# A change to a kernel

A Trainium2 kernel in Tile. Each change is traced through the code before it is run; then its result is given, and at the end why.

## The inputs

From the reference program:

~~~python
D_MODEL = 1024
BATCH = 1
SEQ = 256
DEPTH = 2
N_MIXERS = 2
SSM_EXPAND = 2
D_INNER = SSM_EXPAND * D_MODEL
HEAD_DIM = 64
N_SSM_HEADS = D_INNER // HEAD_DIM
N_GROUPS = 4
HEADS_PER_GROUP = N_SSM_HEADS // N_GROUPS
D_STATE = 128
SSM_CONV = 4
CONV_DIM = D_INNER + 2 * N_GROUPS * D_STATE
IN_PROJ_DIM = 2 * D_INNER + 2 * N_GROUPS * D_STATE + N_SSM_HEADS
CHUNK = 128
CF_KERNEL = 31
N_MEM = 256
XA_HEADS = 4
XA_HEAD_DIM = D_MODEL // XA_HEADS
D_FF = 2816
FFN_CONV = 3
EPS = 1e-6
kernel_name = "hybrid_ssd_conformer_memxattn_convffn"
_first_inputs = setup_inputs
_narrow_inputs = setup_inputs
~~~

The reference program's inputs, by name, type and shape:

~~~text
x: float32 [1, 256, 1024]
mem: float32 [1, 256, 1024]
norm_g: float32 [2, 6, 1024]
ssm_in_w: float32 [1, 1024, 5152]
ssm_conv_w: float32 [1, 4, 3072]
ssm_conv_b: float32 [1, 3072]
ssm_dt_bias: float32 [1, 32]
ssm_A_log: float32 [1, 32]
ssm_D: float32 [1, 32]
ssm_norm_g: float32 [1, 2048]
ssm_out_w: float32 [1, 2048, 1024]
cf_pw1_w: float32 [1, 1024, 2048]
cf_pw1_b: float32 [1, 2048]
cf_dw_w: float32 [1, 31, 1024]
cf_dw_b: float32 [1, 1024]
cf_ln_g: float32 [1, 1024]
cf_ln_b: float32 [1, 1024]
cf_pw2_w: float32 [1, 1024, 1024]
cf_pw2_b: float32 [1, 1024]
xa_mem_g: float32 [2, 1024]
xa_q_w: float32 [2, 1024, 1024]
xa_kv_w: float32 [2, 1024, 2048]
xa_o_w: float32 [2, 1024, 1024]
ffn_in_w: float32 [2, 1024, 5632]
ffn_conv_w: float32 [2, 3, 5632]
ffn_conv_b: float32 [2, 5632]
ffn_out_w: float32 [2, 2816, 1024]
~~~

## The kernel

This version passes the check below.

~~~python
from contextlib import ExitStack
import concourse.bass as bass
import concourse.tile as tile
from concourse import mybir
from concourse.masks import make_identity
from concourse._compat import with_exitstack
F32 = mybir.dt.float32
F32R = mybir.dt.float32r
BF16 = mybir.dt.bfloat16
AF = mybir.ActivationFunctionType
ALU = mybir.AluOpType
AX = mybir.AxisListType
PSUM = bass.MemoryType.PSUM
DRAM = bass.MemoryType.DRAM
P = 128
D = 1024
KT = D // P
T = 256
TT = T // P
DIN = 2048
NH = 32
HD = 64
G = 4
HG = 8
DS = 128
CK = 31
XH = 4
DFF = 2816
FT = DFF // P
EPS = 1e-6
U = 1024
_COLS = [
    ("sconv_w", 4 * 24), ("sconv_b", 24), ("snorm", 16), ("sD", 16),
    ("pw1_b", 16), ("dw_w", 8 * CK), ("dw_b", 8), ("ln_g", 8), ("ln_b", 8),
    ("fconv_w", 2 * 44 * 3), ("fconv_b", 2 * 44),
]
_OFF = {}
_n = 0
for _name, _w in _COLS:
    _OFF[_name] = _n
    _n += _w
NPP = _n
def _plan():
    p = [("B", i) for i in range(G)] + [("C", i) for i in range(G)]
    for i in range(16):
        p += [("xs", i), ("z", i)]
    def run(name, a, b):
        p.extend((name, i) for i in range(a, b))
    run("sout", 0, 16)
    run("k0", 0, 8)
    run("v0", 0, 8)
    run("q0", 0, 8)
    run("o0", 0, 8)
    run("k1", 0, 3)
    run("fi0", 0, 2 * FT)
    run("fo0", 0, FT)
    run("k1", 3, 6)
    run("k1", 6, 8)
    run("v1", 0, 2)
    run("pw1", 0, 16)
    run("v1", 2, 6)
    run("pw2", 0, 8)
    run("v1", 6, 8)
    run("q1", 0, 8)
    run("o1", 0, 8)
    run("fi1", 0, 2 * FT)
    run("fo1", 0, FT)
    return p
PLAN = _plan()
NU = len(PLAN)
NB = 6
NRAW = 4
PLAIN = ("pw1",)
AHEAD = 1
NPOOL = 12
PETAPS = {7: [NPOOL] + list(range(CK - 10, CK))}
NEAR = 6
HOLD = 4
@with_exitstack
def trunk_kernel(ctx: ExitStack, tc: tile.TileContext, x, mem, ws, wdt, pp, hp, gains, memg, pw2b, out):
    nc = tc.nc
    cpool = ctx.enter_context(tc.tile_pool(name="cpool", bufs=1))
    stream = ctx.enter_context(tc.tile_pool(name="stream", bufs=NB))
    big = ctx.enter_context(tc.tile_pool(name="big", bufs=6))
    gpool = ctx.enter_context(tc.tile_pool(name="gpool", bufs=2))
    small = ctx.enter_context(tc.tile_pool(name="small", bufs=4))
    dram = ctx.enter_context(tc.tile_pool(name="dram", bufs=1, space=DRAM))
    ps_mm = ctx.enter_context(tc.tile_pool(name="ps_mm", bufs=4, space=PSUM))
    ps_acc = ctx.enter_context(tc.tile_pool(name="ps_acc", bufs=4, space=PSUM))
    def pmm(name):
        return ps_mm.tile([P, 512], F32, tag="mm", name=name)
    def pacc(name):
        return ps_acc.tile([P, 512], F32, tag="acc", name=name)
    def big_r(name):
        return big.tile([P, 4096], F32R, tag="big", name=name)
    def big_f(name):
        return big.tile([P, 4096], F32, tag="big", name=name)
    xt = [cpool.tile([P, D], F32, tag=f"x{t}", name=f"x{t}") for t in range(TT)]
    nc.sync.dma_start(out=xt[0], in_=x[0:P, :])
    nhalf = cpool.tile([P, 8], F32, tag="nhalf", name="nhalf")
    nc.gpsimd.memset(nhalf, -0.5)
    gq = {}
    def load_gain(key, row, after=None):
        g_t = gpool.tile([P, D], F32, tag="gain", name=f"g_{key}")
        if after is not None:
            nc.gpsimd.tensor_copy(out=g_t[:, 0:1], in_=after)
        nc.sync.dma_start(out=g_t, in_=row.partition_broadcast(P))
        gq[key] = g_t
    load_gain("00", gains[0, 0])
    nc.sync.dma_start(out=xt[1], in_=x[P : 2 * P, :])
    wdt_t = stream.tile([P, U], F32, tag="raw", name="wdt_t", bufs=NRAW)[:, : KT * NH].rearrange("p (k c) -> p k c", k=KT)
    nc.sync.dma_start(out=wdt_t, in_=wdt)
    hp_t = cpool.tile([P, 2 * NH], F32, tag="hp", name="hp_t")
    nc.sync.dma_start(out=hp_t, in_=hp.partition_broadcast(P))
    ppt = cpool.tile([P, NPP], F32, tag="pp", name="ppt")
    nc.sync.dma_start(out=ppt, in_=pp)
    def col(name, i):
        o = _OFF[name] + i
        return ppt[:, o : o + 1]
    ident = cpool.tile([P, P], F32, tag="ident", name="ident")
    make_identity(nc, ident)
    tri = cpool.tile([P, P], F32, tag="tri", name="tri")
    nc.gpsimd.memset(tri, 1.0)
    nc.gpsimd.affine_select(out=tri, in_=tri, pattern=[[1, P]], compare_op=ALU.is_ge, fill=0.0, base=0, channel_multiplier=-1)
    trs = cpool.tile([P, P], F32, tag="trs", name="trs")
    nc.vector.tensor_scalar(out=trs, in0=tri, scalar1=-1.0, scalar2=1.0, op0=ALU.mult, op1=ALU.add)
    ones = cpool.tile([P, P], F32, tag="ones", name="ones")
    nc.vector.memset(ones, 1.0)
    mones = cpool.tile([P, P], F32, tag="mones", name="mones")
    nc.vector.memset(mones, 1.0 / D)
    junk = cpool.tile([P, D], BF16, tag="junk", name="junk")
    raws, halves = {}, {}
    state = {"raw": 0, "split": 0, "use": 0, "first": False, "behind": ()}
    def need_raw(i):
        while state["raw"] <= min(i, NU - 1):
            j = state["raw"]
            r = stream.tile([P, U], F32, tag="raw", name=f"raw{j}", bufs=NRAW)
            nc.sync.dma_start(out=r, in_=ws[j])
            raws[j] = r
            state["raw"] += 1
    def need_split(i):
        while state["split"] <= min(i, NU - 1):
            j = state["split"]
            need_raw(j)
            r = raws.pop(j)
            if PLAN[j][0] in PLAIN:
                halves[j] = (r,)
                state["split"] += 1
                continue
            hi = stream.tile([P, U], F32R, tag="hi", name=f"hi{j}")
            lo = stream.tile([P, U], F32R, tag="lo", name=f"lo{j}")
            with ExitStack() as es:
                for ins in state["behind"]:
                    es.enter_context(tc.issue_after(ins.ins))
                state["behind"] = ()
                if state["first"]:
                    es.enter_context(tc.high_priority())
                split_to(hi, lo, r)
            halves[j] = (hi, lo)
            state["split"] += 1
    kept = {}
    def keep(name, idx):
        kept[name, idx] = take(name, idx)
    def take(name, idx):
        if (name, idx) in kept:
            return kept.pop((name, idx))
        j = state["use"]
        assert PLAN[j] == (name, idx), (PLAN[j], name, idx)
        need_split(j + AHEAD)
        need_raw(j + AHEAD + NRAW)
        state["use"] += 1
        return halves.pop(j)
    def fm_plain(name, idx, act):
        ps = pmm(f"ps_{name}_{idx}")[:, :T]
        w = take(name, idx)[0].rearrange("p (k c) -> p k c", k=KT)
        for k in range(KT):
            nc.tensor.matmul(ps, lhsT=w[:, k], rhs=act[:, k], start=(k == 0), stop=(k == KT - 1))
        tick()
        return ps
    def fm_tile(hl_, act, o):
        hi, lo = (a.rearrange("p (k c) -> p k c", k=KT) for a in hl_)
        ah, al = act
        for k in range(KT):
            nc.tensor.matmul(o, lhsT=hi[:, k], rhs=al[:, k], start=(k == 0), stop=False)
            nc.tensor.matmul(o, lhsT=hi[:, k], rhs=ah[:, k], start=False, stop=False)
            nc.tensor.matmul(o, lhsT=lo[:, k], rhs=ah[:, k], start=False, stop=(k == KT - 1))
    def fm(name, idx, act):
        ps = pmm(f"ps_{name}_{idx}")[:, :T]
        fm_tile(take(name, idx), act, ps)
        tick()
        return ps
    def tm_part(hl_, k, act, accs, t, first, last, hs=(0, 1)):
        hi, lo = hl_
        ah, al = act
        tok = slice(t * P, (t + 1) * P)
        sa, sl = ah(k)[:, tok], al(k)[:, tok]
        for h in hs:
            o = accs[t][h]
            cs = slice(h * 512, (h + 1) * 512)
            nc.tensor.matmul(o, lhsT=sl, rhs=hi[:, cs], start=first, stop=False)
            nc.tensor.matmul(o, lhsT=sa, rhs=lo[:, cs], start=False, stop=False)
            nc.tensor.matmul(o, lhsT=sa, rhs=hi[:, cs], start=False, stop=last)
    def tm(name, n, act, done, hold=HOLD, hooks={}):
        accs = [[pacc(f"a_{name}_{t}_{h}") for h in range(2)] for t in range(TT)]
        for i in range(n - hold):
            if i in hooks:
                hooks[i]()
            u = take(name, i)
            for t in range(TT):
                tm_part(u, i, act, accs, t, i == 0, i == n - 1)
            tick()
        tail = []
        for t in range(TT):
            if t == 0:
                for i in range(n - hold, n):
                    tail.append(take(name, i))
                    tm_part(tail[i - n + hold], i, act, accs, t, i == 0, i == n - 1)
            else:
                for h in range(2):
                    for i in range(n - hold, n):
                        tm_part(tail[i - n + hold], i, act, accs, t, i == 0, i == n - 1, (h,))
                        if i % 2:
                            tick()
            done(t, accs[t])
    clock = {"now": 0, "made": 0}
    pending = []
    def later(n, fn, *args):
        clock["made"] += 1
        pending.append((clock["now"] + n, clock["made"], fn, args))
    def tick():
        clock["now"] += 1
        run_due(clock["now"])
    def run_due(until):
        while True:
            due = sorted(((e[0], e[1], e) for e in pending if e[0] <= until), key=lambda z: z[:2])
            if not due:
                return
            e = due[0][2]
            pending.remove(e)
            e[2](*e[3])
    def rsqrt_col(o, a):
        nc.gpsimd.tensor_tensor(out=o, in0=a, in1=nhalf[:, : a.shape[-1]], op=ALU.pow)
    def split_to(hi, lo, src):
        return (
            nc.scalar.copy(out=hi, in_=src),
            nc.vector.tensor_tensor(out=lo, in0=src, in1=hi, op=ALU.subtract),
        )
    def hl_views(tile_r):
        v = tile_r.rearrange("p (s k c) -> p s k c", s=2, k=KT)
        return v[:, 0], v[:, 1]
    def square_sum(src, name):
        ss = small.tile([P, 2], F32, tag="ss", name=f"ss_{name}")
        for h in range(2):
            nc.scalar.activation(out=junk[:, h * 512 : (h + 1) * 512], in_=src[h], func=AF.Square, scale=1.0 / 32.0, accum_out=ss[:, h : h + 1])
        return ss
    def halves_of(a):
        return [a[:, h * 512 : (h + 1) * 512] for h in range(2)]
    def mean_rsqrt(src, name, tag="rstd", bufs=4):
        ss = square_sum(halves_of(src), name)
        r = small.tile([P, 1], F32, tag=tag, name=f"r_{name}", bufs=bufs)
        nc.vector.tensor_scalar(out=r, in0=ss[:, 0:1], scalar1=ss[:, 1:2], scalar2=EPS, op0=ALU.add, op1=ALU.add)
        rsqrt_col(r, r)
        return r
    def norm(src, gain, name, xn=None):
        r = mean_rsqrt(src, name)
        if xn is None:
            xn = gpool.tile([P, D], F32, tag="xn", name=f"xn_{name}")
        for o, i, g in zip(halves_of(xn), halves_of(src), halves_of(gain)):
            nc.vector.scalar_tensor_tensor(out=o, in0=i, scalar=r, in1=g, op0=ALU.mult, op1=ALU.mult)
        return xn
    def turn(xn, hl_, t, name):
        tok = slice(t * P, (t + 1) * P)
        for h in range(2):
            pt = pmm(f"pt_{name}_{h}")
            for k in range(4):
                nc.tensor.transpose(out=pt[:, k * P : (k + 1) * P], in_=xn[:, h * 512 + k * P : h * 512 + (k + 1) * P], identity=ident)
            ksl = slice(4 * h, 4 * h + 4)
            if not isinstance(hl_, (tuple, list)):
                half = pt.rearrange("p (k c) -> p k c", k=4)
                last = (nc.scalar.copy(out=hl_[:, ksl, tok], in_=half),)
                continue
            last = split_to(hl_[0][:, ksl, tok], hl_[1][:, ksl, tok], pt.rearrange("p (k c) -> p k c", k=4))
        return last
    def post(t, f, gain, name, r1=None, bias=None):
        if bias is not None:
            for o, b in zip(f, halves_of(bias)):
                nc.vector.tensor_tensor(out=o, in0=o, in1=b, op=ALU.add)
        fg = gpool.tile([P, D], F32, tag="xn", name=f"fg_{name}_{t}")
        ss = square_sum(f, f"p{name}_{t}")
        for o, i, g in zip(halves_of(fg), f, halves_of(gain)):
            nc.vector.tensor_tensor(out=o, in0=i, in1=g, op=ALU.mult)
        r = small.tile([P, 1], F32, tag="rstd", name=f"pr_{name}_{t}")
        if r1 is None:
            nc.vector.tensor_scalar(out=r, in0=ss[:, 0:1], scalar1=ss[:, 1:2], scalar2=EPS, op0=ALU.add, op1=ALU.add)
            rsqrt_col(r, r)
        else:
            nc.vector.tensor_scalar(out=r, in0=ss[:, 0:1], scalar1=ss[:, 1:2], scalar2=r1, op0=ALU.add, op1=ALU.mult)
            nc.vector.tensor_scalar(out=r, in0=r, scalar1=r1, scalar2=EPS, op0=ALU.mult, op1=ALU.add)
            rsqrt_col(r, r)
            nc.vector.tensor_tensor(out=r, in0=r, in1=r1, op=ALU.mult)
        for o, xh in zip(halves_of(fg), halves_of(xt[t])):
            nc.vector.scalar_tensor_tensor(out=xh, in0=o, scalar=r, in1=xh, op0=ALU.mult, op1=ALU.add)
        return fg
    class Step:
        def __init__(self, name, gains_, attn=False, **kw):
            self.name, self.gains, self.kw, self.xn, self.attn, self.r = name, gains_, kw, [], attn, []
            self.r1 = kw.pop("r1", None)
        def done(self, t, accs):
            r1 = None if self.r1 is None else self.r1[:, t : t + 1]
            with tc.high_priority():
                xn = post(t, accs, gq[self.gains[0]], self.name, r1=r1, **self.kw)
                if self.attn:
                    for o, i, g in zip(halves_of(xn), halves_of(xt[t]), halves_of(gq[self.gains[1]])):
                        nc.vector.tensor_tensor(out=o, in0=i, in1=g, op=ALU.mult)
                else:
                    norm(xt[t], gq[self.gains[1]], f"{self.name}_{t}", xn)
                self.xn.append(xn)
            if self.attn:
                self.r.append(mean_rsqrt(xt[t], f"{self.name}_{t}", tag="ra", bufs=2))
        def start(self, fills, hl_):
            for f in fills[:1]:
                f()
            with tc.high_priority():
                turn(self.xn[0], hl_, 0, f"{self.name}_0")
            for f in fills[1:]:
                f()
            with tc.high_priority():
                state["behind"] = turn(self.xn[1], hl_, 1, f"{self.name}_1")
    hs = hl_views(big_r("hT_s"))
    xns = [norm(xt[t], gq["00"], f"s_{t}") for t in range(TT)]
    for t in range(TT):
        turn(xns[t], hs, t, f"s_{t}")
    def cut(tile_, *widths):
        o, got = 0, []
        for w in widths:
            got.append(tile_[:, o : o + w])
            o += w
        assert o <= 4096, o
        return got
    BT, CT, Btok, dtv, csn, dta, wend, tmpa, tmpb, tmpc, cv2, *sl1 = cut(
        big_f("sc1"), G * T, G * T, G * P, 64, 64, 64, 32, 64, 64, 64, T, *[P] * 6)
    BT, CT, Btok = (a.rearrange("p (g c) -> p g c", g=G) for a in (BT, CT, Btok))
    mt0, *xs_slots = cut(big_f("sc2"), 2560, *[T] * 6)
    mt1, *sl3 = cut(big_f("sc3"), 2560, *[T] * 6)
    mt_slots = [mt0, mt1]
    xd_slots = xs_slots[4:6] + sl3[0:1]
    sz_slots, cv_slots = sl3[1:4], sl3[4:6] + [cv2]
    xw_slots, prev_slots = sl1[0:3], sl1[3:6]
    dtr, csr = xs_slots[3][:NH], xs_slots[2][:64, :P]
    dth = stream.tile([P, U], F32R, tag="hi", name="dth").rearrange("p (k c) -> p k c", k=KT)
    dtl = stream.tile([P, U], F32R, tag="lo", name="dtl").rearrange("p (k c) -> p k c", k=KT)
    nc.vector.memset(dth.bitcast(F32), 0.0)
    nc.vector.memset(dtl.bitcast(F32), 0.0)
    split_to(dth[:, :, :NH], dtl[:, :, :NH], wdt_t)
    pdt = pmm("pdt")[:, :T]
    fm_tile((dth.rearrange("p k c -> p (k c)"), dtl.rearrange("p k c -> p (k c)")), hs, pdt)
    nc.scalar.copy(out=dtr, in_=pdt[:NH])
    aneg = hp_t[:, NH : 2 * NH]
    nc.scalar.activation(out=aneg, in_=aneg, func=AF.Exp)
    cs_d = dram.tile([64, P], F32, tag="cs_d", name="cs_d")
    def dt_turn():
        ptd = pmm("ptd")
        for c in range(2):
            nc.tensor.transpose(out=ptd[:, c * NH : (c + 1) * NH], in_=dtr[:, c * P : (c + 1) * P], identity=ident[:NH, :NH])
        two = lambda a: a.rearrange("p (c h) -> p c h", c=2)
        bias2 = hp_t[:, 0:NH].unsqueeze(1).broadcast_to([P, 2, NH])
        v = dtv
        nc.vector.tensor_tensor(out=two(v), in0=two(ptd[:, : 2 * NH]), in1=bias2, op=ALU.add)
        nc.vector.scalar_tensor_tensor(out=tmpa, in0=v, scalar=-1.0, in1=v, op0=ALU.mult, op1=ALU.min)
        nc.scalar.activation(out=tmpa, in_=tmpa, func=AF.Exp)
        nc.vector.tensor_scalar(out=tmpb, in0=tmpa, scalar1=2.0, scalar2=None, op0=ALU.add)
        nc.vector.reciprocal(out=tmpb, in_=tmpb)
        nc.vector.tensor_tensor(out=tmpa, in0=tmpa, in1=tmpb, op=ALU.mult)
        nc.vector.tensor_tensor(out=tmpb, in0=tmpa, in1=tmpa, op=ALU.mult)
        nc.vector.tensor_scalar(out=tmpc, in0=tmpb, scalar1=2.0 / 17.0, scalar2=None, op0=ALU.mult)
        for n in (15, 13, 11, 9, 7, 5, 3):
            nc.vector.scalar_tensor_tensor(out=tmpc, in0=tmpc, scalar=2.0 / n, in1=tmpb, op0=ALU.add, op1=ALU.mult)
        nc.vector.scalar_tensor_tensor(out=tmpc, in0=tmpc, scalar=2.0, in1=tmpa, op0=ALU.add, op1=ALU.mult)
        nc.vector.scalar_tensor_tensor(out=dtv, in0=v, scalar=0.0, in1=tmpc, op0=ALU.max, op1=ALU.add)
        nc.vector.scalar_tensor_tensor(out=two(dta), in0=two(dtv), scalar=-1.0, in1=aneg.unsqueeze(1).broadcast_to([P, 2, NH]), op0=ALU.mult, op1=ALU.mult)
    def dt_sums():
        pcs = pmm("pcs")
        nc.tensor.matmul(pcs[:64, 128:256], lhsT=dta, rhs=tri, start=True, stop=True)
        nc.tensor.matmul(pcs[:, 0:64], lhsT=tri, rhs=dta, start=True, stop=True)
        nc.tensor.matmul(pcs[:, 64:96], lhsT=trs, rhs=dta[:, 0:NH], start=True, stop=True)
        nc.vector.tensor_copy(out=csr, in_=pcs[:64, 128:256])
        nc.sync.dma_start(out=cs_d, in_=csr)
        nc.vector.tensor_copy(out=csn, in_=pcs[:, 0:64])
        nc.scalar.activation(out=wend, in_=pcs[:, 64:96], func=AF.Exp)
        nc.vector.tensor_tensor(out=wend, in0=wend, in1=dtv[:, 0:NH], op=ALU.mult)
    later(1, dt_turn)
    later(6, dt_sums)
    later(7, lambda: prep_load(0))
    later(9, lambda: prep(0))
    conv_n = [0]
    def conv4(ps, ct, out_ap):
        acc = cv_slots[conv_n[0] % 3]
        conv_n[0] += 1
        nc.scalar.activation(out=acc, in_=ps, func=AF.Identity, scale=col("sconv_w", 4 * ct + 3), bias=col("sconv_b", ct))
        for s in (1, 2, 3):
            nc.vector.scalar_tensor_tensor(out=acc[:, s:], in0=ps[:, : T - s], scalar=col("sconv_w", 4 * ct + 3 - s), in1=acc[:, s:], op0=ALU.mult, op1=ALU.add)
        nc.scalar.activation(out=out_ap, in_=acc, func=AF.Silu)
    grp = {}
    def prep_load(g):
        slot = mt_slots[g % 2]
        mts = []
        for c in range(2):
            mt = slot[:, c * 1024 : (c + 1) * 1024]
            nc.sync.dma_start(out=mt, in_=cs_d[c * NH + g * HG : c * NH + (g + 1) * HG, :].rearrange("h i -> (h i)").partition_broadcast(P))
            mts.append(mt.rearrange("p (h i) -> p h i", h=HG))
        E3 = slot[:, 2048:].rearrange("p (q i) -> p q i", q=4)
        src = cs_d[NH + g * HG : NH + (g + 1) * HG, :].rearrange("(q two) i -> two q i", two=2)
        for half in range(2):
            nc.sync.dma_start(out=E3[half * 64 : (half + 1) * 64], in_=src[half].partition_broadcast(64))
        grp[g] = (mts, E3)
    def prep(g):
        mts, E3 = grp[g]
        slot = mt_slots[g % 2]
        for c in range(2):
            for h in range(HG):
                j = c * NH + g * HG + h
                nc.vector.tensor_scalar(out=mts[c][:, h], in0=mts[c][:, h], scalar1=csn[:, j : j + 1], scalar2=0.0, op0=ALU.subtract, op1=ALU.min)
        nc.scalar.activation(out=slot, in_=slot, func=AF.Exp)
        pcb = pmm(f"pcb{g}")
        for c in range(2):
            cc = slice(c * P, (c + 1) * P)
            nc.tensor.matmul(pcb[:, cc], lhsT=BT[:, g, cc], rhs=CT[:, g, cc], start=True, stop=True)
        nc.tensor.transpose(out=pcb[:, T : T + P], in_=BT[:, g, :P], identity=ident)
        nc.scalar.copy(out=Btok[:, g], in_=pcb[:, T : T + P])
        cbm = small.tile([P, 2, P], F32, tag="w1", name=f"cbm{g}")
        nc.vector.tensor_tensor(out=cbm, in0=pcb[:, :T].rearrange("p (c i) -> p c i", c=2), in1=tri.unsqueeze(1).broadcast_to([P, 2, P]), op=ALU.mult)
        for c in range(2):
            nc.vector.tensor_tensor(out=mts[c], in0=mts[c], in1=cbm[:, c].unsqueeze(1).broadcast_to([P, HG, P]), op=ALU.mult)
    yg = [hl_views(big_r("yg0")), hl_views(big_r("yg1"))]
    def yh(k):
        return yg[k // 8][0][:, k % 8]
    def yl(k):
        return yg[k // 8][1][:, k % 8]
    sums = {}
    tiles = {}
    def x_turn(ft):
        xs, xd, xw = xs_slots[ft % 4], xd_slots[ft % 3], xw_slots[ft % 3]
        pt = (pmm if ft == 15 else pacc)(f"ptx{ft}")
        for c in range(2):
            nc.tensor.transpose(out=pt[:, c * P : (c + 1) * P], in_=xs[:, c * P : (c + 1) * P], identity=ident)
        he = lambda a: a.rearrange("p (h e) -> p h e", h=2)
        for c in range(2):
            h0 = c * NH + 2 * ft
            cc = slice(c * P, (c + 1) * P)
            nc.vector.tensor_tensor(out=he(xd[:, cc]), in0=he(pt[:, cc]), in1=dtv[:, h0 : h0 + 2].unsqueeze(2).broadcast_to([P, 2, HD]), op=ALU.mult)
        for h in range(2):
            hc_ = slice(h * HD, (h + 1) * HD)
            nc.scalar.activation(out=xw[:, hc_], in_=pt[:, hc_], func=AF.Copy, scale=wend[:, 2 * ft + h : 2 * ft + h + 1])
        tiles[ft] = pt
    def y_diag(ft):
        g, q = ft // 4, ft % 4
        xd, pt = xd_slots[ft % 3], tiles[ft]
        mts = grp[g][0]
        nc.tensor.matmul(pt[:, T : T + P], lhsT=Btok[:, g], rhs=xw_slots[ft % 3], start=True, stop=True)
        py = (pmm if ft >= 14 else pacc)(f"py{ft}")
        for hf in range(2):
            for c in range(2):
                nc.tensor.matmul(
                    py[hf * HD : (hf + 1) * HD, c * P : (c + 1) * P], lhsT=xd[:, c * P + hf * HD : c * P + (hf + 1) * HD],
                    rhs=mts[c][:, 2 * q + hf], start=True, stop=True)
        nc.scalar.copy(out=prev_slots[ft % 3], in_=pt[:, T : T + P])
        tiles[ft] = py
    def y_off(ft):
        g, q = ft // 4, ft % 4
        py, E3 = tiles.pop(ft), grp[g][1]
        nc.tensor.matmul(py[:, T : T + P], lhsT=prev_slots[ft % 3], rhs=CT[:, g, P:], start=True, stop=True)
        yt = small.tile([P, T], F32, tag="w1", name=f"yt{ft}")
        y2 = small.tile([P, P], F32, tag="w1", name=f"y2{ft}")
        nc.vector.scalar_tensor_tensor(out=yt, in0=xs_slots[ft % 4], scalar=col("sD", ft), in1=py[:, :T], op0=ALU.mult, op1=ALU.add)
        nc.vector.tensor_tensor(out=y2, in0=py[:, T : T + P], in1=E3[:, q], op=ALU.mult)
        nc.vector.tensor_tensor(out=yt[:, P:], in0=yt[:, P:], in1=y2, op=ALU.add)
        nc.vector.tensor_tensor(out=yt, in0=yt, in1=sz_slots[ft % 3], op=ALU.mult)
        sq = small.tile([P, T], F32, tag="w1" if ft else "mean", name=f"sq{ft}", bufs=None if ft else 1)
        nc.scalar.activation(out=sq, in_=yt, func=AF.Square)
        nc.scalar.activation(out=yh(ft), in_=yt, func=AF.Copy, scale=col("snorm", ft))
        nc.vector.scalar_tensor_tensor(out=yl(ft), in0=yt, scalar=col("snorm", ft), in1=yh(ft), op0=ALU.mult, op1=ALU.subtract)
        if ft == 0:
            sums["sq"] = sq
        else:
            nc.gpsimd.tensor_tensor(out=sums["sq"], in0=sums["sq"], in1=sq, op=ALU.add)
    for nm, dst, c0 in (("B", BT, 16), ("C", CT, 20)):
        for i in range(G):
            conv4(fm(nm, i, hs), c0 + i, dst[:, i])
    for ft in range(16):
        if ft % 4 == 0 and ft < 12:
            later(4, prep_load, ft // 4 + 1)
            later(6, prep, ft // 4 + 1)
        conv4(fm("xs", ft, hs), ft, xs_slots[ft % 4])
        later(1, x_turn, ft)
        later(3, y_diag, ft)
        later(4, y_off, ft)
        nc.scalar.activation(out=sz_slots[ft % 3], in_=fm("z", ft, hs), func=AF.Silu)
    load_gain("01", gains[0, 1], after=csn[:, 0:1])
    load_gain("02", gains[0, 2], after=csn[:, 0:1])
    r1 = small.tile([P, TT], F32, tag="r1", name="r1", bufs=1)
    def r1_done():
        psq = pmm("psq")
        for t in range(TT):
            nc.tensor.matmul(psq[:, t : t + 1], lhsT=sums["sq"][:, t * P : (t + 1) * P], rhs=ones[:, 0:1], start=True, stop=True)
        nc.vector.tensor_scalar(out=r1, in0=psq[:, :TT], scalar1=1.0 / DIN, scalar2=EPS, op0=ALU.mult, op1=ALU.add)
        rsqrt_col(r1, r1)
    later(6, r1_done)
    def load_mem(l, mv, after):
        gm = gpool.tile([P, D], F32, tag="mem", name=f"gm{l}", bufs=1)
        nc.gpsimd.tensor_copy(out=gm[:, 0:1], in_=after)
        nc.sync.dma_start(out=gm, in_=memg[l].partition_broadcast(P))
        for t in range(TT):
            m = gpool.tile([P, D], F32, tag="xn", name=f"mem{l}_{t}")
            nc.gpsimd.tensor_copy(out=m[:, 0:1], in_=after)
            nc.sync.dma_start(out=m, in_=mem[t * P : (t + 1) * P, :])
            later(2 + 2 * t, lambda t_, m_: later(2, turn, norm(m_, gm, f"m{l}_{t_}", m_), mv, t_, f"m{l}_{t_}"), t, m)
    def k_unit(l, i, mv, kv):
        split_to(kv[0][:, i], kv[1][:, i], fm(f"k{l}", i, mv))
    def v_views(l):
        v4 = big_r(f"v{l}").rearrange("p (s t c) -> p s t c", s=2, t=TT)
        return v4[:, 0], v4[:, 1]
    def v_chunk(l, i, mv, vv, between=None):
        ps = pmm(f"ps_v{l}_{i}")
        us = [[a.rearrange("p (k c) -> p k c", k=4) for a in take(f"v{l}", 2 * i + c)] for c in range(2)]
        for t in range(TT):
            tok = slice(t * P, (t + 1) * P)
            o = ps[:, t * T : (t + 1) * T]
            for k in range(KT):
                hi, lo = (a[:, k % 4] for a in us[k // 4])
                nc.tensor.matmul(o, lhsT=mv[1][:, k, tok], rhs=hi, start=(k == 0), stop=False)
                nc.tensor.matmul(o, lhsT=mv[0][:, k, tok], rhs=lo, start=False, stop=False)
                nc.tensor.matmul(o, lhsT=mv[0][:, k, tok], rhs=hi, start=False, stop=(k == KT - 1))
            tick()
            if t == 0 and between is not None:
                between()
        cs = slice(i * T, (i + 1) * T)
        split_to(vv[0][:, :, cs], vv[1][:, :, cs], ps.rearrange("p (t c) -> p t c", t=TT))
    mv0 = hl_views(big_r("memT0"))
    later(7, load_mem, 0, mv0, r1[:, 0:1])
    st_s = Step("s", ("01", "02"), attn=True, r1=r1)
    tm("sout", 16, (yh, yl), st_s.done)
    def attention(l, ha, rs, kv, vv, done, mid=None):
        qT = hl_views(big_r(f"qT{l}"))
        pvs = {}
        st = small.tile([P, XH, TT, 2], F32, tag="st", name=f"st{l}", bufs=1)
        rq = small.tile([P, 2, TT], F32, tag="rq", name=f"rq{l}", bufs=1)
        for t in range(TT):
            for s, f in ((0, 1.0 / 16.0), (1, -1.0 / 16.0)):
                nc.vector.tensor_scalar(out=rq[:, s, t : t + 1], in0=rs[t], scalar1=f, scalar2=None, op0=ALU.mult)
        late = {}
        def scores(h):
            ps = pmm(f"psc{l}_{h}")
            pv = pvs[h] = small.tile([P, TT, T], F32, tag="w2", name=f"pv{l}_{h}", bufs=3)
            for t in range(TT):
                o = ps[:, t * T : (t + 1) * T]
                tok = slice(t * P, (t + 1) * P)
                for k in range(2):
                    d = 2 * h + k
                    nc.tensor.matmul(o, lhsT=qT[1][:, d, tok], rhs=kv[0][:, d], start=(k == 0), stop=False)
                    nc.tensor.matmul(o, lhsT=qT[0][:, d, tok], rhs=kv[1][:, d], start=False, stop=False)
                    nc.tensor.matmul(o, lhsT=qT[0][:, d, tok], rhs=kv[0][:, d], start=False, stop=(k == 1))
            mx = st[:, h, :, 0]
            nc.vector.tensor_reduce(out=mx, in_=ps.rearrange("p (t c) -> p t c", t=TT), axis=AX.X, op=ALU.max)
            nc.vector.tensor_tensor(out=mx, in0=mx, in1=rq[:, 1], op=ALU.mult)
            for t in range(TT):
                nc.scalar.activation(out=pv[:, t], in_=ps[:, t * T : (t + 1) * T], func=AF.Exp, scale=rq[:, 0, t : t + 1], bias=st[:, h, t, 0:1], accum_out=st[:, h, t, 1:2])
            nc.vector.reciprocal(out=st[:, h, :, 1], in_=st[:, h, :, 1])
            for t in range(TT):
                nc.vector.tensor_scalar(out=pv[:, t], in0=pv[:, t], scalar1=st[:, h, t, 1:2], scalar2=None, op0=ALU.mult)
        def p_turn(h):
            if h == 0:
                late["p"] = big_r(f"ptr{l}").rearrange("p (h s m c) -> p h s m c", h=XH, s=2, m=2)
            ptv = late["p"]
            pt = pmm(f"ptp{l}_{h}")
            for m in range(2):
                for t in range(TT):
                    nc.tensor.transpose(out=pt[:, m * T + t * P : m * T + (t + 1) * P], in_=pvs[h][:, t, m * P : (m + 1) * P], identity=ident)
            split_to(ptv[:, h, 0], ptv[:, h, 1], pt.rearrange("p (m c) -> p m c", m=2))
        def values(h):
            if h == 0:
                late["o"] = hl_views(big_r(f"oT{l}"))
            oT, ptv = late["o"], late["p"]
            po = pmm(f"po{l}_{h}")
            for c in range(2):
                o = po[:, c * T : (c + 1) * T]
                cs = slice(h * T + c * P, h * T + (c + 1) * P)
                for m in range(2):
                    nc.tensor.matmul(o, lhsT=vv[0][:, m, cs], rhs=ptv[:, h, 1, m], start=(m == 0), stop=False)
                    nc.tensor.matmul(o, lhsT=vv[1][:, m, cs], rhs=ptv[:, h, 0, m], start=False, stop=False)
                    nc.tensor.matmul(o, lhsT=vv[0][:, m, cs], rhs=ptv[:, h, 0, m], start=False, stop=(m == 1))
            sl = slice(2 * h, 2 * h + 2)
            split_to(oT[0][:, sl], oT[1][:, sl], po.rearrange("p (k c) -> p k c", k=2))
        for i in range(KT):
            ps = fm(f"q{l}", i, ha)
            split_to(qT[0][:, i], qT[1][:, i], ps)
            if i % 2:
                later(1, scores, i // 2)
                later(3, p_turn, i // 2)
                later(4, values, i // 2)
        run_due(clock["now"])
        if mid is not None:
            mid()
        tm(f"o{l}", KT, (lambda k: late["o"][0][:, k], lambda k: late["o"][1][:, k]), done)
    def ffn(l, hf, done):
        hid = [hl_views(big_r(f"hid{l}_{i}")) for i in range(3)]
        for i in range(FT):
            acc = small.tile([P, 2, T], F32, tag="w2", name=f"facc{l}_{i}", bufs=3)
            for c in range(2):
                ct = l * 44 + c * FT + i
                u = fm(f"fi{l}", 2 * i + c, hf)
                nc.scalar.activation(out=acc[:, c], in_=u, func=AF.Identity, scale=col("fconv_w", 3 * ct + 2), bias=col("fconv_b", ct))
                for s in (1, 2):
                    nc.vector.scalar_tensor_tensor(out=acc[:, c, s:], in0=u[:, : T - s], scalar=col("fconv_w", 3 * ct + 2 - s), in1=acc[:, c, s:], op0=ALU.mult, op1=ALU.add)
            nc.scalar.activation(out=acc[:, 0], in_=acc[:, 0], func=AF.Silu)
            nc.vector.tensor_tensor(out=acc[:, 1], in0=acc[:, 0], in1=acc[:, 1], op=ALU.mult)
            split_to(hid[i // 8][0][:, i % 8], hid[i // 8][1][:, i % 8], acc[:, 1])
        tm(f"fo{l}", FT, (lambda k: hid[k // 8][0][:, k % 8], lambda k: hid[k // 8][1][:, k % 8]), done)
    ha0 = hl_views(big_r("hT_a0"))
    kv0 = hl_views(big_r("k0"))
    vv0 = v_views(0)
    st_s.start([lambda: [k_unit(0, i, mv0, kv0) for i in range(2)], lambda: [k_unit(0, i, mv0, kv0) for i in range(2, 8)], lambda: [v_chunk(0, i, mv0, vv0) for i in range(4)]], ha0)
    def gains_for(*keys):
        for k in keys:
            load_gain(k, gains[int(k[0]), int(k[1])])
    later(3, gains_for, "03", "04")
    st_a0 = Step("a0", ("03", "04"))
    mv1 = []
    def mem1():
        mv1.extend(hl_views(big_r("memT1")))
        load_mem(1, mv1, gq["04"][:, 0:1])
    attention(0, ha0, st_s.r, kv0, vv0, st_a0.done, mid=mem1)
    hf0 = hl_views(big_r("hT_f0"))
    kv1 = hl_views(big_r("k1"))
    st_a0.start([lambda: k_unit(1, 0, mv1, kv1), lambda: [k_unit(1, i, mv1, kv1) for i in (1, 2)]], hf0)
    st_f0 = Step("f0", ("05", "10"))
    later(4, gains_for, "05", "10")
    ffn(0, hf0, st_f0.done)
    hc_ = big_f("hT_c")
    hc = hc_[:, : KT * T].rearrange("p (k c) -> p k c", k=KT)
    qones = hc_[:, KT * T : KT * T + P]
    nc.gpsimd.memset(qones, 2.0 / D)
    st_f0.start([lambda: k_unit(1, 3, mv1, kv1), lambda: [k_unit(1, i, mv1, kv1) for i in (4, 5)]], hc)
    cc_ = big_f("cc")
    cin = cc_[:, : 8 * T].rearrange("p (k c) -> p k c", k=8)
    cout = cc_[:, 8 * T :].rearrange("p (k c) -> p k c", k=8)
    pbuf = big_f("pbuf").rearrange("p (k c) -> p k c", c=T)
    made = {"p": 0}
    def tap(i, s):
        return col("dw_w", i * CK + CK - 1 - s)
    def conv(i):
        acc = pacc(f"cacc{i}").rearrange("p (c t) -> p c t", c=2)
        on_pe = PETAPS.get(i, ())
        for n, s in enumerate(on_pe):
            nc.tensor.matmul(acc[:, 0, s:], lhsT=diag[i, s], rhs=cin[:, i, : T - s], start=(n == 0), stop=(n == len(on_pe) - 1))
        with tc.high_priority():
            for c in range(2):
                s = NPOOL + c
                if s not in on_pe:
                    nc.scalar.activation(out=acc[:, c, s:], in_=cin[:, i, : T - s], func=AF.Copy, scale=tap(i, s))
        for s in range(NPOOL + 2, CK):
            if s in on_pe:
                continue
            o = acc[:, (s - NPOOL) % 2, s:]
            nc.vector.scalar_tensor_tensor(out=o, in0=cin[:, i, : T - s], scalar=tap(i, s), in1=o, op0=ALU.mult, op1=ALU.add)
        sums = [cout[:, i]]
        nc.scalar.activation(out=cout[:, i], in_=cin[:, i], func=AF.Identity, scale=tap(i, 0), bias=col("dw_b", i))
        for s in range(1, NPOOL):
            q = pbuf[:, made["p"] % 16]
            made["p"] += 1
            nc.scalar.activation(out=q[:, s:], in_=cin[:, i, : T - s], func=AF.Copy, scale=tap(i, s))
            if s == 1:
                sums.append(q)
            else:
                o = sums[s % 2][:, s:]
                nc.gpsimd.tensor_tensor(out=o, in0=o, in1=q[:, s:], op=ALU.add)
        nc.gpsimd.tensor_tensor(out=cout[:, i, 1:], in0=cout[:, i, 1:], in1=sums[1][:, 1:], op=ALU.add)
        return i, acc
    def conv_sum(i, acc):
        for c in range(2):
            o = cout[:, i, NPOOL + c :]
            nc.vector.tensor_tensor(out=o, in0=o, in1=acc[:, c, NPOOL + c :], op=ALU.add)
    for k in (("k1", 6), ("k1", 7), ("v1", 0), ("v1", 1)):
        keep(*k)
    later(6, gains_for, "11", "12")
    diag = {}
    for i, taps in PETAPS.items():
        for s in taps:
            diag[i, s] = hc_[:, KT * T + (1 + len(diag)) * P :][:, :P]
            nc.scalar.activation(out=diag[i, s], in_=ident, func=AF.Copy, scale=tap(i, s))
    assert len(diag) < 16
    state["first"] = True
    parts = []
    for i in range(8):
        pa = fm_plain("pw1", 2 * i, hc)
        pg = fm_plain("pw1", 2 * i + 1, hc)
        sg = small.tile([P, T], F32, tag="w1", name=f"sg{i}")
        with tc.high_priority():
            nc.scalar.activation(out=sg, in_=pg, func=AF.Sigmoid, bias=col("pw1_b", 8 + i))
            nc.vector.scalar_tensor_tensor(out=cin[:, i], in0=pa, scalar=col("pw1_b", i), in1=sg, op0=ALU.add, op1=ALU.mult)
        parts.append(conv(i))
        if i:
            conv_sum(*parts[i - 1])
        if i == NEAR:
            near = pacc("near")[:, :T]
            for j in range(4):
                nc.tensor.matmul(near, lhsT=qones, rhs=cout[:, j], start=(j == 0), stop=(j == 3))
    conv_sum(*parts[7])
    def centre(tiles):
        for i in tiles:
            nc.vector.tensor_tensor(out=cout[:, i], in0=cout[:, i], in1=near, op=ALU.subtract)
    centre(range(8))
    vv1 = v_views(1)
    k_unit(1, 6, mv1, kv1)
    k_unit(1, 7, mv1, kv1)
    pmean = pacc("pmean")[:, :T]
    pgram = [pacc(f"pgram{t}")[:, :P] for t in range(TT)]
    def sums(tiles):
        for i in tiles:
            nc.tensor.matmul(pmean, lhsT=mones, rhs=cout[:, i], start=(i == 0), stop=(i == 7))
            for t in range(TT):
                ct = cout[:, i, t * P : (t + 1) * P]
                nc.tensor.matmul(pgram[t], lhsT=ct, rhs=ct, start=(i == 0), stop=(i == 7))
    sums(range(5))
    v_chunk(1, 0, mv1, vv1)
    sums(range(5, 8))
    nc.scalar.activation(out=junk[:, 0:1], in_=cout[:, 7, 0:1], func=AF.Silu)
    lr = small.tile([P, 2, TT], F32, tag="lr", name="lr", bufs=1)
    for t in range(TT):
        for c, (src, f) in enumerate(((pgram[t], 1.0 / D), (pmean[:, t * P : (t + 1) * P], 1.0))):
            dj = small.tile([P, P], F32, tag="w1", name=f"dj{t}{c}")
            nc.vector.scalar_tensor_tensor(out=dj, in0=src, scalar=f, in1=ident, op0=ALU.mult, op1=ALU.mult, accum_out=lr[:, c, t : t + 1])
    rs = small.tile([P, TT], F32, tag="lrs", name="rs", bufs=1)
    nc.vector.tensor_tensor(out=rs, in0=lr[:, 1], in1=lr[:, 1], op=ALU.mult)
    nc.vector.scalar_tensor_tensor(out=rs, in0=lr[:, 0], scalar=EPS, in1=rs, op0=ALU.add, op1=ALU.subtract)
    rsqrt_col(rs, rs)
    for i in range(8):
        nc.vector.tensor_tensor(out=cout[:, i], in0=cout[:, i], in1=pmean, op=ALU.subtract)
    prb = pacc("prb")
    def spread():
        for t in range(TT):
            nc.tensor.matmul(prb[:, t * P : (t + 1) * P], lhsT=rs[:, t : t + 1].broadcast_to([P, P]), rhs=ident, start=True, stop=True)
    state["first"] = False
    v_chunk(1, 1, mv1, vv1, spread)
    v_chunk(1, 2, mv1, vv1)
    yc = hl_views(big_r("yc"))
    for i in range(8):
        nc.vector.tensor_tensor(out=cout[:, i], in0=cout[:, i], in1=prb[:, :T], op=ALU.mult)
        nc.scalar.activation(out=cout[:, i], in_=cout[:, i], func=AF.Silu, scale=col("ln_g", i), bias=col("ln_b", i))
        split_to(yc[0][:, i], yc[1][:, i], cout[:, i])
    b2 = gpool.tile([P, D], F32, tag="mem", name="b2", bufs=1)
    nc.sync.dma_start(out=b2, in_=pw2b.partition_broadcast(P))
    st_c = Step("c", ("11", "12"), attn=True, bias=b2)
    tm("pw2", KT, (lambda k: yc[0][:, k], lambda k: yc[1][:, k]), st_c.done)
    ha1 = hl_views(big_r("hT_a1"))
    st_c.start([lambda: None, lambda: v_chunk(1, 3, mv1, vv1)], ha1)
    later(3, gains_for, "13", "14")
    st_a1 = Step("a1", ("13", "14"))
    attention(1, ha1, st_c.r, kv1, vv1, st_a1.done)
    hf1 = hl_views(big_r("hT_f1"))
    st_a1.start([], hf1)
    later(4, gains_for, "15")
    def done_f1(t, accs):
        post(t, accs, gq["15"], "f1")
        nc.sync.dma_start(out=out[t * P : (t + 1) * P, :], in_=xt[t])
    ffn(1, hf1, done_f1)
    assert not pending, pending
def _layout(i):
    import numpy as np
    A = {k: np.asarray(v) for k, v in i.items()}
    win = A["ssm_in_w"][0]
    XB, BB, CB, DT = DIN, 2 * DIN, 2 * DIN + G * DS, 2 * DIN + 2 * G * DS
    fm_src = {
        "z": win[:, :DIN], "xs": win[:, XB:BB], "B": win[:, BB:CB], "C": win[:, CB:DT],
        "k0": A["xa_kv_w"][0][:, :D], "k1": A["xa_kv_w"][1][:, :D],
        "v0": A["xa_kv_w"][0][:, D:], "v1": A["xa_kv_w"][1][:, D:],
        "q0": A["xa_q_w"][0], "q1": A["xa_q_w"][1],
    }
    pair_src = {"pw1": A["cf_pw1_w"][0], "fi0": A["ffn_in_w"][0], "fi1": A["ffn_in_w"][1]}
    tm_src = {
        "sout": A["ssm_out_w"][0], "o0": A["xa_o_w"][0], "o1": A["xa_o_w"][1], "pw2": A["cf_pw2_w"][0],
        "fo0": A["ffn_out_w"][0], "fo1": A["ffn_out_w"][1],
    }
    ws = np.empty((NU, P, U), np.float32)
    for j, (name, n) in enumerate(PLAN):
        if name[0] == "v":
            c = fm_src[name].reshape(2, 4, P, -1)[n % 2, :, :, n // 2 * 256 : (n // 2 + 1) * 256]
            ws[j] = c.transpose(1, 0, 2).reshape(P, U)
        elif name in fm_src:
            c = fm_src[name].reshape(KT, P, -1)[..., n * P : (n + 1) * P]
            ws[j] = c.transpose(1, 0, 2).reshape(P, U)
        elif name in pair_src:
            c = pair_src[name].reshape(KT, P, 2, -1)[:, :, n % 2, n // 2 * P : (n // 2 + 1) * P]
            ws[j] = c.transpose(1, 0, 2).reshape(P, U)
        else:
            ws[j] = tm_src[name].reshape(-1, P, D)[n]
    wdt = np.ascontiguousarray(win[:, DT:].reshape(KT, P, NH).transpose(1, 0, 2))
    def ch(a):
        a = a.reshape(a.shape[:-1] + (-1, P))
        return np.moveaxis(a, -1, 0)
    pp = np.empty((P, NPP), np.float32)
    def put(name, a):
        w = dict(_COLS)[name]
        pp[:, _OFF[name] : _OFF[name] + w] = a.reshape(P, w)
    put("sconv_w", ch(A["ssm_conv_w"][0]).transpose(0, 2, 1))
    put("sconv_b", ch(A["ssm_conv_b"][0]))
    put("snorm", ch(A["ssm_norm_g"][0]))
    put("sD", ch(np.repeat(A["ssm_D"][0], HD)))
    put("pw1_b", ch(A["cf_pw1_b"][0]))
    put("dw_w", ch(A["cf_dw_w"][0]).transpose(0, 2, 1))
    put("dw_b", ch(A["cf_dw_b"][0]))
    put("ln_g", ch(A["cf_ln_g"][0]))
    put("ln_b", ch(A["cf_ln_b"][0]))
    put("fconv_w", ch(A["ffn_conv_w"]).transpose(0, 1, 3, 2))
    put("fconv_b", ch(A["ffn_conv_b"]))
    hp = np.concatenate([A["ssm_dt_bias"][0], A["ssm_A_log"][0]])
    return {
        "x": A["x"][0], "mem": A["mem"][0], "ws": ws, "wdt": wdt, "pp": pp, "hp": hp,
        "gains": A["norm_g"], "memg": A["xa_mem_g"], "pw2b": A["cf_pw2_b"][0],
    }
_INS = ["x", "mem", "ws", "wdt", "pp", "hp", "gains", "memg", "pw2b"]
_OUTS = [((T, D), "float32")]
def kernel(**inputs):
    import numpy as _np
    import concourse.bacc as _bacc
    import concourse.tile as _tile
    from concourse import mybir as _mybir
    from concourse.bass_utils import run_bass_kernel_spmd as _run
    laid = _layout(inputs)
    nc = _bacc.Bacc("TRN2", target_bir_lowering=False, num_devices=1)
    arrays, args = {}, []
    for name in _INS:
        a = _np.ascontiguousarray(laid[name])
        arrays[f"in_{name}_dram"] = a
        args.append(nc.dram_tensor(f"in_{name}_dram", a.shape, _mybir.dt.from_np(a.dtype), kind="ExternalInput").ap())
    for i, (shape, dtype) in enumerate(_OUTS):
        dt = _mybir.dt.from_np(_np.dtype(dtype))
        args.append(nc.dram_tensor(f"out_{i}_dram", shape, dt, kind="ExternalOutput").ap())
    with _tile.TileContext(nc) as tc:
        trunk_kernel(tc, *args)
    r = _run(nc, [arrays], core_ids=[0])
    got = tuple(r.results[0][f"out_{i}_dram"] for i in range(len(_OUTS)))
    return got[0].reshape(1, T, D)
~~~

## The check

Each version is built for the chip and then run in the instruction-level simulator with its race detector on. The run must end, and the outputs must be finite and agree with the reference within bounds. A version can fail by a data race, a semaphore race, a deadlock, NaN or inf, wrong values, a read of memory that it has not written, or a refusal by the build. The simulator fills memory that was never written with NaN and refuses most reads of bytes that still belong to an earlier tile. Tile gives a tile its slot at its first write; tiles of one tag take their slots in the order in which the code first writes them, while other ready work may be reordered; a deadlock over slots is found when the kernel is built.

## Change 1, to the kernel above

~~~diff
--- before.py
+++ after.py
@@ -268,12 +268,27 @@
         for o, i, g in zip(halves_of(xn), halves_of(src), halves_of(gain)):
             nc.vector.scalar_tensor_tensor(out=o, in0=i, scalar=r, in1=g, op0=ALU.mult, op1=ALU.mult)
         return xn
+    def scaled(xn, src, gain, name):
+        with tc.high_priority():
+            for o, i, g in zip(halves_of(xn), halves_of(src), halves_of(gain)):
+                nc.vector.tensor_tensor(out=o, in0=i, in1=g, op=ALU.mult)
+            r = mean_rsqrt(src, name)
+            dr = small.tile([P, P], F32, tag="dr", name=f"dr_{name}", bufs=2)
+            nc.vector.tensor_scalar(out=dr, in0=ident, scalar1=r, scalar2=None, op0=ALU.mult)
+        return xn, dr
     def turn(xn, hl_, t, name):
+        dr = None
+        if isinstance(xn, tuple):
+            xn, dr = xn
         tok = slice(t * P, (t + 1) * P)
         for h in range(2):
             pt = pmm(f"pt_{name}_{h}")
             for k in range(4):
-                nc.tensor.transpose(out=pt[:, k * P : (k + 1) * P], in_=xn[:, h * 512 + k * P : h * 512 + (k + 1) * P], identity=ident)
+                o, i = pt[:, k * P : (k + 1) * P], xn[:, h * 512 + k * P : h * 512 + (k + 1) * P]
+                if dr is None:
+                    nc.tensor.transpose(out=o, in_=i, identity=ident)
+                else:
+                    nc.tensor.matmul(o, lhsT=i, rhs=dr, start=True, stop=True)
             ksl = slice(4 * h, 4 * h + 4)
             if not isinstance(hl_, (tuple, list)):
                 half = pt.rearrange("p (k c) -> p k c", k=4)
@@ -313,7 +328,7 @@
                     for o, i, g in zip(halves_of(xn), halves_of(xt[t]), halves_of(gq[self.gains[1]])):
                         nc.vector.tensor_tensor(out=o, in0=i, in1=g, op=ALU.mult)
                 else:
-                    norm(xt[t], gq[self.gains[1]], f"{self.name}_{t}", xn)
+                    xn = scaled(xn, xt[t], gq[self.gains[1]], f"{self.name}_{t}")
                 self.xn.append(xn)
             if self.attn:
                 self.r.append(mean_rsqrt(xt[t], f"{self.name}_{t}", tag="ra", bufs=2))
~~~

### Trace

1. Hunks in order.
 - Hunk 1 adds `scaled`: it writes `xn = src * gain` in halves, gets `r` from `mean_rsqrt`, and creates `dr`, a [128,128] F32 tile in pool `small` under the new tag "dr" with `bufs=2`.
 - `turn` now accepts a tuple. With a `dr` it replaces each transpose into `pt[:, k*128:(k+1)*128]` by a matmul with `rhs=dr`.
 - Hunk 2: `Step.done`, non-attention branch, replaces `norm(..., xn)` by `xn = scaled(xn, ...)`, so `self.xn` holds tuples there.

2. Who uses the new branch? `attn=False` Steps are `st_a0`, `st_f0` and `st_a1`. Each one's `start` passes `self.xn[0]` and `self.xn[1]` to `turn`. `st_s` and `st_c` have `attn=True` and keep plain APs, as do `xns` and `load_mem`. The test `isinstance(xn, tuple)` separates them, so no tuple reaches a slicing expression.

3. Does the algebra hold? `lhsT=i` is [128 tokens, 128 features] and `rhs=dr` is [128 tokens, 128 tokens]. A matmul gives lhsT.T @ rhs, so out[f, j] = sum over t of xn[t, f]·dr[t, j]. `dr = ident * r` per partition is diag(r), so out[f, j] = xn[j, f]·r[j]. That equals the transpose of the old `src * r * gain`. The first trip, h=0 k=0, reads columns 0..127 into bank columns 0..127; a middle trip, h=0 k=3, reads 384..511 into 384..511; the last, h=1 k=3, reads 896..1023 into 384..511 of a second `pt`. Indices match the removed line.

4. Do four `start=True` writes in one bank spoil each other? Each is a complete single-matmul group on disjoint columns. The Trainium skill says `first_mm` clears bits and not data, so the earlier three blocks stay. Output is 128 fp32 columns, within one 2 KiB bank. Closed.

5. Operands. `tensor_scalar(out=dr, in0=ident, scalar1=r, ...)` is VectorE, SBUF only, with a [P,1] fp32 pointer. `r` comes from `rsqrt_col(r, r)` on GpSimd, and Tile orders it. `ident` is written by `make_identity` at the start. Matmul operands are both F32 in SBUF, as for `dta` and `tri`. In `scaled`, the new `xn` writes overwrite the `fg` tile that `post` returned; `post` reads `fg` last in its final loop, which ends before `scaled` is traced, and Tile tracks the WAR. Legal.

6. Could the "dr" slots deadlock? Each Step makes two, for t=0 and t=1, and both are read by the two `turn` calls in `start`. The next Step's pair, `st_f0` after `st_a0`, is first written after the whole `ffn(0, ...)` code. Two tiles over two slots rotate with the readers of the earlier pair already traced. No cycle is seen.

7. Does the new tag fit? `dr` costs 128·4 = 512 bytes per partition, times 2 = 1024. The passing kernel is added up per partition, tiles padded to 32 bytes.
 - `cpool`: x0 and x1 8192; nhalf 32; hp 64·4 = 256; pp: 96+24+16+16+16+248+8+8+8+264+88 = 792 columns, 3168; ident, tri, trs, ones, mones 5·512 = 2560; junk 1024·2 = 2048. Sum 16256.
 - `stream`: raw 4·4096 = 16384; hi 6·4096 = 24576; lo 24576. Sum 65536.
 - `big`: 6·16384 = 98304.
 - `gpool`: gain 2·4096, xn 2·4096, mem 1·4096. Sum 20480.
 - `small`: ss 4·32 = 128; rstd 128; w1 4·1024 = 4096; mean 1024; r1 32; ra 64; st 4·2·2·4 = 64; rq 32; w2 3·2048 = 6144; lr 32; lrs 32. Sum 11776.

8. Total before: 16256 + 65536 = 81792; + 98304 = 180096; + 20480 = 200576; + 11776 = 212352. The Trainium skill's SBUF page gives 224 KiB active less a 16 KiB descriptor scratch, about 208 KiB: 229376 − 16384 = 212992. The old kernel leaves 640 bytes. With `dr` the total is 212352 + 1024 = 213376, which exceeds 212992 by 384 bytes.

9. Can any of those bytes be shared or freed? All the pools are entered by `ctx.enter_context` on the kernel's own ExitStack, so all are open until the end and none overlaps another. "dr" is a tag of its own, so it does not borrow a `w1` slot. `dram` and the two PSUM pools lie outside SBUF. Even without padding the small tiles, the saving is checked: nhalf 0; ss 4·(32−8) = 96; rstd 4·28 = 112; ra 2·28 = 56; r1 24; rq 16; lr 16; lrs 24; that is 344, less than 384. The total stays over by 40 bytes, so the overflow does not depend on the padding rule.

10. Remaining places. `turn` still sets `last` from `split_to` or the `nc.scalar.copy` tuple, so `state["behind"]` is filled as before. `halves_of` and `mean_rsqrt` are closures defined before use. The high-priority context nests inside `done`'s own.

11. Weighing. The arithmetic, PSUM use, operand rules and slot rotation all hold. The one fault is space: 1024 new bytes against 640 free, met during the build before any instruction runs. What doubt remains is the exact usable limit, which is given as approximately 208 KiB. The forecast is a refusal by the build for lack of SBUF.

Verdict before the run: the build refuses it (chance of passing: 13 in 100).

### Result

The version was refused by the build.

~~~text
ValueError: Not enough space for pool "small" with 12.5 kb per partition, max_allocated=0 in MemoryType.SB. There was 11.96875 kb per partition left
  Pool allocated at kernel.py:86
  line 854, in kernel: trunk_kernel(tc, *args)
~~~

## Trying a fix

Steps 7 and 8 found it. The 12.5 kb for "small" are 11776 + 1024 bytes; 11.96875 kb, or 12256 bytes, were left, 544 short. One "dr" buffer would still miss by 32, but `dr` can borrow existing `w1` slots, idle around these turns.

~~~diff
--- before.py
+++ after.py
@@ -274,5 +274,5 @@
                 nc.vector.tensor_tensor(out=o, in0=i, in1=g, op=ALU.mult)
             r = mean_rsqrt(src, name)
-            dr = small.tile([P, P], F32, tag="dr", name=f"dr_{name}", bufs=2)
+            dr = small.tile([P, P], F32, tag="w1", name=f"dr_{name}")
             nc.vector.tensor_scalar(out=dr, in0=ident, scalar1=r, scalar2=None, op0=ALU.mult)
         return xn, dr
~~~

A 512-byte `dr` fits a 1024-byte `w1` slot, so "small" returns to 11776 bytes, 480 below the space left. The new risk is slot rotation over four buffers: two `dr` tiles live from `done` to `turn`, while `yt`, `sq` and `dj` tiles come earlier and `sg` tiles later, so no cycle appears. Numerical difference of the fp32 diagonal matmul, hidden until now by the build refusal, is the smaller doubt. Chance of passing: 90 in 100.

The patched version passed the check.

The run confirms that `dr` fits in `w1` slots and that the values and the slot order pass; the patched version was not run on a chip. It cures the fault and keeps the whole change, giving up only slots of its own, so that `dr` may wait for `w1` slots. "`dj` tiles come earlier and `sg` tiles later" is false of the `dj` and `sg` tiles for all three Steps: for `st_a0` and `st_f0` both come later, for `st_a1` both earlier. Tag "w2" is another place, untested.

## Why change 1 failed

A pool reserves every slot of each of its tags, used or idle, and must fit in what the other pools leave. The rule comes from the message and from the way tiles of one tag share slots. Before the change the old tags of `small` fitted with 480 bytes to spare, less than even one more [P, P] F32 slot.

On a chip. The build refuses this version, so no program exists and nothing reaches a chip.

The trace in hindsight. Steps 7 and 8 decided it; the sum in step 7 holds, and with it the pool size.

False: step 8's use of 212992 as the usable limit, and with it "leaves 640 bytes" and the overrun of 384 bytes. The result gives 480 and 544, since 200576 + 12256 = 212832 usable, 160 below the approximate limit taken from the skill page; what uses those 160 is not shown. Step 9's "over by 40 bytes" becomes 200, its conclusion unchanged. Step 11 repeats "640 free".

Also false: step 6's "after the whole `ffn(0, ...)` code". `st_f0.done` is called by the `tm` inside `ffn`. The earlier pair's readers are traced before that all the same.

The result settles the padding doubt: the padded sizes match. The patched version, which keeps `dr` and the matmul in `turn`, bears out steps 3 to 5 in the simulator. It does not test step 6, since `dr` no longer has a tag of its own.

To carry over. When a change adds a tile under a new tag, makes a tag's largest tile larger or raises its `bufs`, add up all SBUF pools in bytes with every slot and the 32-byte padding; where the remainder is a few hundred bytes, an approximate limit from a page can be 160 bytes too high, so a fit by less than that is not certain.
